# A change to a kernel

A Trainium2 kernel in raw Bass. Each change is traced through the code before it is run; then its result is given, and at the end why.

## The inputs

From the reference program:

~~~python
D_MODEL = 1024
BATCH = 1
SEQ = 256
DEPTH = 2
GRID_W = 64
CTX_LEN = 256
RET_HEADS = 4
RET_QK_HEAD = 128
RET_V_HEAD = 256
RET_QK_WIDTH = RET_HEADS * RET_QK_HEAD
RET_V_WIDTH = RET_HEADS * RET_V_HEAD
CONV_WIDTH = 1024
CONV_TAPS = 3
D_FF = 2816
CHUNK = 128
N_MOD = 9
ROPE_BASE = 10000.0
NORM_EPS = 1e-6
IN_SECTIONS = (RET_QK_WIDTH, RET_V_WIDTH, RET_QK_WIDTH, RET_V_WIDTH, CONV_WIDTH, CONV_WIDTH, CONV_WIDTH, D_MODEL, D_MODEL)
IN_WIDTH = 2 * RET_QK_WIDTH + 2 * RET_V_WIDTH + 3 * CONV_WIDTH + 2 * D_MODEL
KV_WIDTH = RET_QK_WIDTH + RET_V_WIDTH
kernel_name = "hybrid_retention_shortconv_macaron_dit"
_drawn_inputs = setup_inputs
def setup_inputs(seed: int = 0) -> dict:
    key = jax.random.key(seed)
    ks = jax.random.split(key, 20)
    def nrm(k, shape, scale=1.0):
        return jax.random.normal(k, shape, jnp.float32) * scale
    base_decay = jnp.log1p(-jnp.power(2.0, -5.0 - jnp.arange(RET_HEADS, dtype=jnp.float32)))
    return {
        "x": nrm(ks[0], (BATCH, SEQ, D_MODEL)),
        "c": nrm(ks[1], (BATCH, D_MODEL)),
        "ctx": nrm(ks[2], (BATCH, CTX_LEN, D_MODEL)),
        "c_ctx": nrm(ks[3], (D_MODEL,)),
        "norm_w": 1.0 + nrm(ks[4], (DEPTH, 3, D_MODEL), 0.05),
        "w_mod": nrm(ks[5], (DEPTH, D_MODEL, N_MOD * D_MODEL), 0.3 * D_MODEL ** -0.5),
        "b_mod": nrm(ks[6], (DEPTH, N_MOD * D_MODEL), 0.02),
        "ffn1_w_up": nrm(ks[7], (DEPTH, D_MODEL, 2 * D_FF), D_MODEL ** -0.5),
        "ffn1_w_down": nrm(ks[8], (DEPTH, D_FF, D_MODEL), D_FF ** -0.5),
        "w_in": nrm(ks[9], (DEPTH, D_MODEL, IN_WIDTH), D_MODEL ** -0.5),
        "ret_log_decay": base_decay[None, None, :] * (1.0 + nrm(ks[10], (DEPTH, 2, RET_HEADS), 0.05)),
        "conv_w": nrm(ks[11], (DEPTH, CONV_TAPS, CONV_WIDTH), CONV_TAPS ** -0.5),
        "w_ret_out": nrm(ks[12], (DEPTH, RET_V_WIDTH, D_MODEL), RET_V_WIDTH ** -0.5),
        "w_conv_out": nrm(ks[13], (DEPTH, CONV_WIDTH, D_MODEL), CONV_WIDTH ** -0.5),
        "w_out": nrm(ks[14], (DEPTH, D_MODEL, D_MODEL), D_MODEL ** -0.5),
        "ffn2_w_up": nrm(ks[15], (DEPTH, D_MODEL, 2 * D_FF), D_MODEL ** -0.5),
        "ffn2_w_down": nrm(ks[16], (DEPTH, D_FF, D_MODEL), D_FF ** -0.5),
        "final_norm_w": 1.0 + nrm(ks[17], (D_MODEL,), 0.05),
    }
def setup_inputs(seed=0):
    import zlib
    import numpy as np
    out = dict(_drawn_inputs(seed))
    spreads = {}
    factors = {'c_ctx': 3.007, 'norm_w': 2.982}
    for name, (base, spread) in spreads.items():
        noise = np.random.default_rng([zlib.crc32(name.encode()), seed]).standard_normal(out[name].shape)
        drawn = base * np.exp(spread * noise) if base else spread * noise
        out[name] = __import__('jax').numpy.asarray(drawn.astype(out[name].dtype))
    for name, factor in factors.items():
        out[name] = (out[name] * factor).astype(out[name].dtype)
    return out
~~~

## The kernel

This version passes the check below. Parts that the changes do not touch are left out, as marked.

~~~python
import math
from contextlib import ExitStack
import numpy as np
import concourse.bass as bass
from concourse import mybir
F32 = mybir.dt.float32
F32R = mybir.dt.float32r
ACT = mybir.ActivationFunctionType
ALU = mybir.AluOpType
AXX = mybir.AxisListType.X
P = 128
D = 1024
KT = D // P
NX = 256
NC = 256
DEPTH = 2
HEADS, DK, DV = 4, 128, 256
FF = 2816
JF = FF // P
# ... lines 20 to 22 left out
UW = 1024
SLOTS = 6
LEAD = 3
SECTIONS = 9
COL_K, COL_V, COL_Q, COL_G, COL_CB, COL_CC, COL_CX, COL_GR, COL_GC = (
# ... lines 28 to 34 stand in the diff
def constants():
    p = np.arange(P)
# ... lines 37 to 44 stand in the diff
    inv = (np.float32(ROPE_BASE) ** (-np.arange(n_freq, dtype=np.float32) / np.float32(n_freq))).astype(np.float32)
    pos = np.stack([tok // GRID_W, tok % GRID_W]).astype(np.float32)
    ang = pos[p // 64][:, :] * inv[p % 32][:, None]
# ... lines 48 to 56 left out
    mix[:, CM_CF:CM_CF + 512] = (q + NC - key).reshape(P, 512)
    mix[:, CM_CB:CM_CB + 512] = (NX - q + key).reshape(P, 512)
    return keep, mix
# ... lines 60 to 65 stand in the diff
class Stage:
    def __init__(self, kind, layer, T, which=0):
        self.kind, self.layer, self.T, self.which = kind, layer, T, which
        self.segs = T // NX
        self.cols = slice(0, T)
        self.split = 0
        self.halves = []
class Plan:
    def __init__(self):
        self.uses = [0] * 8
        self.stages = []
        self.u = self.o = self.pr = self.gt = self.hc = self.mix = self.score = self.ov = 0
# ... lines 78 to 84 stand in the diff
def slots_of_mods(stages):
    regions, now = [], []
    for s in stages:
# ... lines 88 to 100 left out
def plan():
    p = Plan()
    def stage(kind, layer, T, units, operands=0, which=0):
# ... lines 104 to 106 left out
        s.rows = kind in ("down", "out") and T == NX
# ... lines 108 to 121 left out
    for layer in range(DEPTH):
        last = layer == DEPTH - 1
# ... lines 124 to 147 left out
    sec, k = 2, 0
# ... lines 149 to 162 left out
    p.c_acc = p.acc(6)
    for at, s in enumerate(p.stages):
        after = p.stages[at + 1] if at + 1 < len(p.stages) else None
# ... lines 166 to 174 stand in the diff
            s.acc = [p.acc(c % 4) for c in range(4)]
            for c in range(4, s.n):
                totals(s.u + c, 1)
# ... lines 178 to 230 left out
        elif s.kind in ("down", "out"):
# ... lines 232 to 243 left out
            for n, h in order:
                p.sq += 1
                s.sq[n, h] = p.sq
                if n:
                    p.add += 1
                    s.add[n, h] = p.add
# ... lines 250 to 253 left out
                s.half_acc[0].append(p.acc(3))
            after.halves = [p.hn, p.hn + 1]
# ... lines 256 to 265 stand in the diff
            if rows and s.kind == "out" and c >= 3:
                slot = SLOTS + c - 4 if c > 3 else SLOTS + 4
            elif rows and s.kind == "up" and c in (6, 7):
                slot = SLOTS + c - 6
            elif rows and s.kind == "down" and JF - 8 <= c < JF - 4:
                slot = SLOTS + c - (JF - 8)
            p.slot[u], p.prior[u] = slot, user.get(slot)
            user[slot] = u
            uses[slot] = p.landed[u] = uses.get(slot, 0) + (32 if s.kind == "up" and slot >= SLOTS else 16)
    return p
def build(nc, x, c, ctx_in, c_ctx, norm_w, w_mod, b_mod, up1, down1, w_in, log_decay, conv_w,
          w_ret, w_conv, w_out, up2, down2, final_w, keep_in, mix_in, out):
    pl = plan()
    stages = pl.stages
    es = ExitStack()
    cursor = [1152]
    def place(name, shape, dt=F32, at=None):
        size = 4 * int(np.prod(shape[1:]))
        if at is None:
            at = cursor[0]
            cursor[0] += (size + 31) // 32 * 32
        return nc.alloc_sbuf_tensor_at(name, shape, dt, offset=at)
    H = place("H", [P, KT, 512])
    XN = place("XN", [P, KT, 2, 512], F32, cursor[0])
    Y = place("Y", [P, KT, 2, 512], F32R)
    zone = cursor[0]
# ... lines 292 to 301 left out
    DEC = place("DEC", [P, HEADS, 4, 256], F32, zone + 32768)
    O = place("O", [P, KT, 512], F32, zone + 32768 + 16384)
    ROT = place("ROT", [P, 2, HEADS, NX], F32, zone + 24576)
    KQH = place("KQH", [P, HEADS, 2, 512], F32R, zone + 32768 + 16384)
    KTT = place("KTT", [P, HEADS, 512], F32, zone + 65536)
    QTT = place("QTT", [P, HEADS, 512], F32, zone + 65536 + 8192)
    KQL = [place(f"KQL{i}", [P, HEADS, 512], F32R, zone + 65536 + 8192 * i) for i in range(2)]
    V = place("V", [P, 4, HEADS * DV], F32R, zone + 65536 + 16384)
    M = place("M", [P, KT, 2, 512], F32R, zone + 65536)
    PARTS = place("PARTS", [P, 2, 2, 512], F32, zone + 90112)
    MODRAW = [place(f"MODRAW{s}", [P, UW], F32, zone + 90112 + 4096 * s) for s in range(2)]
    WM = [place(f"WM{b}", [P, 4, GROUP], F32, zone + 4096 * b) for b in range(16)]
# ... lines 314 to 327 stand in the diff
    SQACC = place("SQACC", [P, 512])
    RB = place("RB", [P, 512])
    CV = place("CV", [P, 512])
    U = place("U", [P, 2, 258])
    MODACC = place("MODACC", [P, 2, UW])
    MT = place("MT", [P, 512])
    MR = place("MR", [P, 64])
    CK = place("CK", [P, CK_W])
    ONES = place("ONES", [P, P])
    VT = place("VT", [P, 256])
    MODS = place("MODS", [P, DEPTH * SECTIONS, 2, KT])
    AMUL = place("AMUL", [P, 2, KT])
    GATE = place("GATE", [P, 2, KT])
    SC = place("SC", [P, 2, KT])
# ... lines 342 to 348 left out
    with es:
        B = [es.enter_context(nc.psum_tensor(f"bank{i}", [P, 512], F32)) for i in range(8)]
        def sem(name):
            return es.enter_context(nc.semaphore(name))
        raw_landed = [sem(f"raw_landed{s}") for s in range(SLOTS + 5)]
        mod_landed = [sem(f"mod_landed{s}") for s in range(2)]
        drained = [sem(f"drained{b}") for b in range(8)]
# ... lines 356 to 361 left out
        ht_turned, row_done, xrow_done, xsq_done, ssb_done = (
            sem("ht_turned"), sem("row_done"), sem("xrow_done"), sem("xsq_done"), sem("ssb_done"))
        xroot_done, xinv_done, xn_left, xn_right, xn_turned, scaled, dense = (
            sem("xroot_done"), sem("xinv_done"), sem("xn_left"), sem("xn_right"), sem("xn_turned"), sem("scaled"),
            sem("dense"))
        hi_done, lo_done, unit_done, half_done, tail_added = (
            sem("hi_done"), sem("lo_done"), sem("unit_done"), sem("half_done"), sem("tail_added"))
        prod_done, ophi_done, oplo_done, mix_done = (
            sem("prod_done"), sem("ophi_done"), sem("oplo_done"), sem("mix_done"))
        sq_done, sqsum_done, ss_done, rb_done = (
            sem("sq_done"), sem("sqsum_done"), sem("ss_done"), sem("rb_done"))
        y_done, yhi_done, ylo_done, amul_done, gate_set = (
            sem("y_done"), sem("yhi_done"), sem("ylo_done"), sem("amul_done"), sem("gate_set"))
        rot_landed = [sem("k_swapped"), sem("q_swapped")]
        rope_part, rope_done = sem("rope_part"), sem("rope_done")
        kq_hi, kq_lo = sem("kq_hi"), sem("kq_lo")
        v_hi, v_lo, p_hi, p_lo = sem("v_hi"), sem("v_lo"), sem("p_hi"), sem("p_lo")
        exp_done, dec_part, dec_done = sem("exp_done"), sem("dec_part"), sem("dec_done")
        score_done, ov_done, osq_done, osum_done, on_done = (
            sem("score_done"), sem("ov_done"), sem("osq_done"), sem("osum_done"), sem("on_done"))
        hss_done, hrb_done = sem("hss_done"), sem("hrb_done")
        half_row_done, half_scaled, half_base_done = (
            sem("half_row_done"), sem("half_scaled"), sem("half_base_done"))
        mod_step, mod_fin, mod_sum, mods_ready = (
            sem("mod_step"), sem("mod_fin"), sem("mod_sum"), sem("mods_ready"))
        small_set, vec_turned, x_turned = (
            sem("small_set"), sem("vec_turned"), sem("x_turned"))
        c_turned, sc_wide, wm_used, cols_done, mods0_done = (
# ... lines 390 to 397 stand in the diff
        last_u = pl.u
        def spare(tensor, j, n):
            return tensor[:, j:j + n, :, HALF:2 * HALF]
        def strip(slot, raw=False):
            home = (S if raw else Z) if slot < SLOTS + 4 else (XN if raw else Y)
            return home, (slot - SLOTS) % 4
        def weights(u, part):
            slot = pl.slot[u]
            if slot < SLOTS:
                return (HI, LO)[part][slot][:, 0:unit_words(u)]
            home, e = strip(slot)
# ... lines 409 to 414 stand in the diff
            home, e = strip(slot)
            return home[:, 4 * e + 2 * part + kk // 4, kk // 2 % 2, at:at + P]
        def gate_row(r, c):
            return H[:, 4 * r + 2 * c:4 * r + 2 * c + 2, HALF:2 * HALF]
        def raw_weights(u):
            slot = pl.slot[u]
            if slot < SLOTS:
                return RAW[slot][:, 0:unit_words(u)]
            home, e = strip(slot, raw=True)
# ... lines 424 to 431 left out
        def drain_wait(eng, acc):
            eng.wait_ge(drained[acc.bank], acc.use)
        def bank_wait(eng, acc):
            if acc.use > 1:
                eng.wait_ge(drained[acc.bank], acc.use - 1)
# ... lines 437 to 454 left out
        def _(sp):
            def load(u, src):
                slot = pl.slot[u]
                if pl.prior[u] is not None:
                    sp.wait_ge(unit_done, pl.prior[u] + 1)
                dst = raw_weights(u)
                if slot < SLOTS:
                    dst = dst.rearrange("p (k n) -> p k n", k=src.shape[1])
                else:
                    dst = dst.rearrange("p c a n -> p (c a) n")
                    if src.shape[1] == KT:
                        for e in range(2):
                            sp.dma_start(dst[:, :, e * P:(e + 1) * P], src.rearrange("p (b e) n -> p b e n", e=2)[:, :, e, :]
                                         ).then_inc(raw_landed[slot], 16)
                        return
                    src = src.rearrange("p k (b n) -> p (k b) n", n=HALF)
                sp.dma_start(dst, src).then_inc(raw_landed[slot], 16)
            def block_of(w, k0, nk, col):
                v = w.rearrange("(k p) n -> p k n", p=P)
                return v[:, k0:k0 + nk, col:col + P]
            for t, src in enumerate((x[0], ctx_in[0])):
                sp.dma_start(XROWS[:, 2 * t:2 * t + 2, :], src.rearrange("(t p) d -> p t d", p=P)
                             ).then_inc(x_landed[t], 16)
                if t == 0:
                    sp.dma_start(CK[:], keep_in).then_inc(keep_landed, 16)
            for s in stages:
                if s.kind == "ada":
                    up_s, wu = follows(s), UP[0][0]
                    def load_mod(b):
                        g, sec, k0 = b // 4, 1 - b % 4 // 2, 4 * (b % 2)
# ... lines 485 to 506 stand in the diff
                        load(s.u + cc, block_of(w, 0, KT, (cc // 2) * P + (cc % 2) * FF))
                elif s.rows:
                    w = (w_out[s.layer] if s.kind == "out" else DOWN[s.which][s.layer])
                    for cc in range(s.n):
                        load(s.u + cc, w.rearrange("(k p) n -> p k n", p=P)[:, cc:cc + 1, :])
                elif s.kind == "down":
                    w = DOWN[s.which][s.layer]
                    for cc in range(s.n):
                        k0 = KT * (cc % 3)
                        load(s.u + cc, block_of(w, k0, min(KT, JF - k0), (cc // 3) * P))
                elif s.kind in ("k", "q", "g", "out", "conv", "gates"):
# ... lines 518 to 522 left out
                    if s.kind == "conv":
                        r = stages[stages.index(s) - 2]
                        sp.wait_ge(ov_done, r.ov + r.nO * HEADS)
                    for cc in range(s.n):
                        if s.wide and s.kind == "conv" and cc == 12:
                            sp.wait_ge(gates_set, 2)
                            sp.wait_ge(ov_done, pl.ov)
                            for i in range(2):
                                sp.dma_start(MODACC[0:1, i, :], MR[:, KT * i:KT * i + KT]).then_inc(gate_rows, 16)
# ... lines 532 to 550 left out
        def _(pe):
            mm = nc.tensor.matmul
# ... lines 553 to 646 left out
            def row_stage(s, X, operands, between=None):
                last = s.n - 5
# ... lines 649 to 679 left out
            def row_units(s, t, between=None):
# ... lines 681 to 684 left out
                for k in range(KT):
# ... lines 686 to 688 left out
                    for cc in range(4):
# ... lines 690 to 696 left out
                        if t == 1 and k == KT - 1:
                            ins.then_inc(unit_done, 1)
            def keep_clock(n, bank=6):
                for _ in range(n):
                    mm(B[bank][:, 0:P], ONES[:], ONES[:], start=True, stop=True)
            def sumsq(s, h):
# ... lines 703 to 705 left out
                mm(B[4][:, 0:HALF], ONES[:], SQACC[:, cols], start=True, stop=True).then_inc(ss_done, 1)
            pe.wait_ge(small_set, 1)
            keep_clock(16, 3)
            pe.wait_ge(keep_landed, 16)
            ident = CK[:, CK_ID:CK_ID + P]
            pe.wait_ge(c_landed, 32)
            nc.tensor.transpose(B[6][:, 0:2 * KT], CROWS[:], ident[0:2 * KT, 0:2 * KT]).then_inc(c_turned, 1)
            keep_clock(6, 3)
            for s in stages:
                T = s.T
                if s.kind == "ada":
# ... lines 717 to 756 stand in the diff
                            if half == 0:
                                bank_wait(pe, s.turn[k])
                            for t in range(2 * half, 2 * half + 2):
                                ins = nc.tensor.transpose(B[s.turn[k].bank][:, t * P:(t + 1) * P],
# ... lines 761 to 763 left out
                    bank_wait(pe, s.vec_acc)
                    pe.wait_ge(vec_landed, 16 * 5)
                    for g in range(2):
# ... lines 767 to 816 stand in the diff
                        row_units(s, 0, lambda: turn_rows(before, 1))
                        row_units(s, 1)
# ... lines 819 to 822 left out
                    for cc in range(4, s.n):
                        unit(s, cc, s.acc[cc], Y)
                elif s.kind == "q":
                    for cc in range(4):
                        unit(s, cc, s.acc[cc], Y)
                elif s.kind == "v":
                    for cc in range(8):
                        half, kp = cc // 4, cc % 4
                        u = s.u + cc
                        pe.wait_ge(lo_done, u + 1)
# ... lines 833 to 841 left out
                        ins.then_inc(unit_done, 1)
# ... lines 843 to 931 left out
                elif s.kind in ("down", "out"):
# ... lines 933 to 942 left out
                    for h, cols in enumerate(HCOLS):
                        for i, u in enumerate(tail):
                            part, to = i % pt, i // pt
# ... lines 946 to 961 left out
        def _(act):
            A = nc.scalar.activation
            split_at = [0]
            def split_upto(u):
                while split_at[0] <= min(u, last_u - 1):
                    v = split_at[0]
                    split_at[0] += 1
                    act.wait_ge(raw_landed[pl.slot[v]], pl.landed[v])
                    A(weights(v, 0), raw_weights(v), ACT.Copy).then_inc(hi_done, 1)
# ... lines 971 to 1053 left out
            def mix_load(s):
                if s.kind == "k":
                    act.wait_ge(unit_done, s.u)
# ... lines 1057 to 1059 left out
            for g, parts in enumerate((
                    ((b_mod[0], 0), (norm_w.rearrange("l i d -> (l i d)"), 72), (final_w, 120)),
                    ((b_mod[1], 0), (conv_w.rearrange("l i d -> (l i d)"), 72)))):
                for src, r in parts:
                    rows = src.rearrange("(r p) -> r p", p=P)
                    act.dma_start(VROWS[r:r + rows.shape[0], g, :], rows).then_inc(vec_landed, 16)
# ... lines 1066 to 1070 left out
            A(SC[:].rearrange("p c k -> p (c k)"), B[6][:, 0:2 * KT], ACT.Silu).then_inc(drained[6], 1)
# ... lines 1072 to 1075 left out
                    act.wait_ge(x_landed[1], 16)
                    act.wait_ge(x_summed, 1)
                A(SQOUT[t % 2][:], XROWS[:, t, :], ACT.Square, accum_out=SS4[:, t:t + 1]).then_inc(x_summed, 1)
# ... lines 1079 to 1094 stand in the diff
                                  scale=AMUL[:, h, k:k + 1]).then_inc(y0_hi, 1)
                    def h_copy(*ks):
                        for k in ks:
                            act.wait_ge(x_turned, k + 1)
                            A(H[:, k, :], B[s.turn[k].bank][:], ACT.Copy).then_inc(drained[s.turn[k].bank], 1)
# ... lines 1100 to 1122 stand in the diff
                        step(s.u + cc)
                        if cc % 2 == 0 and s.wide:
                            if j > 1:
# ... lines 1126 to 1135 left out
                        elif cc % 2 == 0:
                            act.wait_ge(unit_done, s.u + cc + 1)
                            if j > 1:
                                drain_wait(act, s.acc[2 * (j - 2) + 1])
                            A(TMP[:, o % 2, cols], B[s.acc[cc].bank][:, cols], ACT.Silu
                              ).then_inc(drained[s.acc[cc].bank], 1)
# ... lines 1142 to 1399 left out
        def _(dve):
            V_ = nc.vector
            split_at = [0]
            stored = [1]
            def split_upto(u):
                while split_at[0] <= min(u, last_u - 1):
                    v = split_at[0]
                    split_at[0] += 1
                    dve.wait_ge(hi_done, v + 1)
                    V_.tensor_tensor(weights(v, 1), raw_weights(v), weights(v, 0).bitcast(F32), ALU.subtract).then_inc(lo_done, 1)
# ... lines 1410 to 1430 left out
            def mod_store(sec):
                dve.wait_ge(mod_sum, sec - 1)
                total = B[5][:, 0:64].rearrange("p (c m r) -> p c m r", c=2, r=4)
                bias_at = VT_BMOD[sec // SECTIONS] + sec % SECTIONS * KT
                for r in range(4):
                    rows = slice(32 * r, 32 * r + 32)
# ... lines 1437 to 1529 left out
            def gate_row_dense(r, c):
                dve.wait_ge(gate_rows, 32 + 16 * 7)
                rows = MODACC[:, r, :].rearrange("p (q c a b) -> p c a b q", c=2, a=2, b=2)
                V_.tensor_copy(gate_row(r, c).rearrange("p a (b q) -> p a b q", b=2), rows[:, c, :, :, :]).then_inc(dense, 1)
            def row_residual(s, r, t, c):
                i = 2 * t + c
                acc, part = s.acc[i], PARTS[:, c, :, HALF:2 * HALF]
# ... lines 1537 to 1543 left out
            def last_residual(s, e):
                part, x = PARTS[:, 1, :, HALF:2 * HALF], xrow(1, 1)
# ... lines 1546 to 1585 left out
            def merge(s, cc, src, dst=None):
                dve.wait_ge(half_copied, s.hc + cc + 1)
                acc = s.acc[cc]
                V_.tensor_tensor(src if dst is None else dst, B[acc.bank][:, 0:HALF], src, ALU.add
                                 ).then_inc(drained[acc.bank], 1)
            def value_lo(s, half):
                for tt in range(4):
                    dve.wait_ge(v_hi, 8 * s.layer + 4 * half + tt + 1)
                    V_.tensor_tensor(VL[s.layer][half][:, :, tt, :], VR[s.layer][half][:, :, tt, :],
                                     v_half(half, tt).bitcast(F32), ALU.subtract).then_inc(v_lo, 1)
            def operand_lo(s, o, X):
                dve.wait_ge(ophi_done, o + 1)
                V_.tensor_tensor(X[:, o - s.o, 1, s.cols], TMP[:, 2 + o % 2, s.cols],
                                 X[:, o - s.o, 0, s.cols].bitcast(F32), ALU.subtract).then_inc(oplo_done, 1)
            V_.memset(ONES[:], 1.0).then_inc(small_set, 1)
            V_.memset(EPST[:], EPS).then_inc(small_set, 1)
            V_.memset(U[:], 0.0).then_inc(small_set, 1)
# ... lines 1603 to 1630 stand in the diff
                                V_.tensor_scalar(TMP[:, k % 4, cs], XN[:, k, 1, cs], AMUL[:, h, k:k + 1],
                                                 MODS[:, 0, h, k:k + 1], ALU.mult, ALU.add).then_inc(full_done, 1)
                    def y0_low(*ks):
                        for k in ks:
                            dve.wait_ge(y0_hi, 2 * k + 2)
                            dve.wait_ge(full_done, 2 * k + 2)
                            V_.tensor_tensor(Y[:, k, 1, :], TMP[:, k % 4, :], Y[:, k, 0, :].bitcast(F32), ALU.subtract
                                             ).then_inc(y0_lo, 1)
                    def xn(*ks):
                        for k in ks:
                            drain_wait(dve, s.turn[k])
                            V_.tensor_tensor(XN[:, k, 1, :], H[:, k, :], RB[:], ALU.mult).then_inc(xn_done, 1)
                    dve.wait_ge(x_landed[1], 16)
                    V_.scalar_tensor_tensor(TMP[:, 0:2, :].rearrange("p a n -> p (a n)"), XROWS[:, 3, :], 1.0, XROWS[:, 3, :],
                                            ALU.mult, ALU.mult, accum_out=SS4[:, 3:4]).then_inc(ctx_summed, 1)
                    def h_copy(*ks):
                        for k in ks:
                            dve.wait_ge(x_turned, k + 1)
                            V_.tensor_copy(H[:, k, :], B[s.turn[k].bank][:]).then_inc(drained[s.turn[k].bank], 1)
                    h_copy(2)
# ... lines 1651 to 1653 left out
                    for t in range(4):
                        V_.tensor_scalar(DIAG[:, t * P:(t + 1) * P], CK[:, CK_ID:CK_ID + P], RT4[:, t:t + 1], None,
# ... lines 1656 to 1694 stand in the diff
                        step(u)
                        if cc % 2 == 0 and s.wide:
                            merge(s, cc, TMP[:, o % 2, HALF:2 * HALF])
                        elif s.wide:
# ... lines 1699 to 1703 left out
                            V_.tensor_tensor(TMP[:, 2 + o % 2, cols], TMP[:, 2 + o % 2, HALF:2 * HALF], TMP[:, o % 2, cols],
                                             ALU.mult).then_inc(prod_done, 1)
                        elif cc % 2 == 1:
                            if cc > 1:
                                operand_lo(s, o - 1, Z)
                            dve.wait_ge(unit_done, u + 1)
                            drain_wait(dve, s.acc[cc - 1])
                            V_.tensor_tensor(TMP[:, 2 + o % 2, cols], B[s.acc[cc].bank][:, cols], TMP[:, o % 2, cols],
                                             ALU.mult).then_inc(drained[s.acc[cc].bank], 1)
# ... lines 1713 to 1789 left out
                elif s.kind == "v":
# ... lines 1791 to 1793 left out
                    at = stages.index(s)
# ... lines 1795 to 2036 left out
~~~

## The check

Each version is built for the chip and then run in the instruction-level simulator with its race detector on. The run must end, and the outputs must be finite and agree with the reference within bounds. A version can fail by a data race, a semaphore race, a deadlock, NaN or inf, wrong values, a read of memory that it has not written, or a refusal by the build. The simulator fills memory that was never written with NaN and refuses most reads of bytes that still belong to an earlier tile.

## Change 1, to the kernel above

~~~diff
--- before.py
+++ after.py
@@ -28,7 +28,7 @@
     0, 512, 1536, 2048, 3072, 4096, 5120, 6144, 7168)
 VT_BMOD = (0, 128)
 VT_NORM, VT_FINAL, VT_CONV = 72, 120, 200
-CK_ID, CK_QS, CK_COMB, CK_W = 0, 128, 256, 258
+CK_ID, CK_QS, CK_COMB, CK_W = 0, 128, 256, 260
 CM_COS, CM_SIN, CM_REL, CM_RELP, CM_RELN, CM_CF, CM_CB = (
     0, 256, 512, 1024, 1536, 2048, 2560)
 CM_W = 3072
@@ -37,8 +37,8 @@
     keep = np.zeros((P, CK_W), np.float32)
     keep[p, CK_ID + p] = 1.0
     keep[:, CK_QS:CK_QS + P] = (p[:, None] % 32 == p[None, :] % 32)
-    keep[p % 32 == 0, CK_COMB] = 1.0
-    keep[p % 32 == 1, CK_COMB + 1] = 1.0
+    for row in range(4):
+        keep[p % 32 == row, CK_COMB + row] = 1.0
     mix = np.zeros((P, CM_W), np.float32)
     tok = np.arange(NX)
     n_freq = DK // 4
@@ -60,6 +60,7 @@
 HALF = 256
 GROUP = 256
 V_SPARE = (2, 4)
+PAIRS = ((0, 2), (1, 3))
 class Acc:
     def __init__(self, bank, use):
         self.bank, self.use = bank, use
@@ -78,7 +79,7 @@
         self.hn = self.sq = self.add = self.on = self.hh = self.splits = 0
         self.pieces, self.loads, self.totals, self.stores = {}, {}, {}, {}
         self.total_acc = {}
-        self.slot, self.prior, self.landed = {}, {}, {}
+        self.slot, self.prior, self.landed, self.pair = {}, {}, {}, {}
     def acc(self, bank):
         self.uses[bank] += 1
         return Acc(bank, self.uses[bank])
@@ -166,9 +167,9 @@
         if s.kind == "ada":
             s.turn = [p.acc(b) for b in (7, 5, 6, 4, 0, 1, 2, 3)]
             s.vec_acc = p.acc(6)
-            s.rb_acc = p.acc(6)
-            s.rows = [[p.acc(4), p.acc(5)] for g in range(4)]
-            s.cols_acc = [[p.acc(6), p.acc(7)] for g in range(4)]
+            s.rb_acc = p.acc(7)
+            s.rows = [p.acc(4 + g % 2) for g in range(4)]
+            s.cols_acc = [p.acc(7 - g % 2) for g in range(4)]
             after.halves = []
         elif s.kind in ("up", "k"):
             totals(s.u, 4)
@@ -256,10 +257,16 @@
             p.hn += 2
             after.ss_acc = [p.acc(4) for _ in after.halves]
     user, uses = {}, {}
+    for i, pair in enumerate(PAIRS):
+        for e, u in enumerate(pair):
+            p.slot[u], p.prior[u], p.pair[u] = u, None, (i, e)
+        user[2 * i] = user[2 * i + 1] = pair[1]
     for s in p.stages:
         rows = s.layer == DEPTH - 1 and s.T == NX
         for c in range(s.n):
             u = s.u + c
+            if u in p.pair:
+                continue
             slot = (u + (rows and s.kind in ("up", "down"))) % SLOTS
             if s.kind in ("v", "g"):
                 slot = (V_SPARE[s.layer] + 2 + c % 4) % SLOTS
@@ -314,14 +321,16 @@
     XROWS = place("XROWS", [P, 4, D], F32, zone + 65536)
     VROWS = place("VROWS", [P, 2, P], F32, zone + 81920)
     CROWS = place("CROWS", [2 * KT, P], F32, zone + 82944)
-    ADAROWS = place("ADAROWS", [P, 2, 2, GROUP], F32, zone + 83968)
-    SCW = place("SCW", [P, KT, 32], F32, zone + 88064)
+    ADAROWS = place("ADAROWS", [P, 2, GROUP], F32, zone + 83968)
+    SCW = place("SCW", [P, KT, 2, 32], F32, zone + 88064)
     DIAG = place("DIAG", [P, 512], F32, zone + 94208)
     SQOUT = [place(f"SQOUT{t}", [P, D], F32, zone + 90112 + 4096 * t) for t in range(2)]
     S = place("S", [P, JF, 2, 512], F32, zone)
     VR, VL = [[[place(f"{n}{l}{i}", [P, 2, 4, DV], dt, cursor[0] + 4 * UW * (SLOTS * i + V_SPARE[l])) for i in range(2)]
                for l in range(DEPTH)] for n, dt in (("VR", F32), ("VL", F32R))]
     RAW = [place(f"RAW{s}", [P, UW], F32, cursor[0] + 4 * UW * s) for s in range(SLOTS)]
+    RAWP, LOP, HIP = [[place(f"{n}{i}", [P, KT, 2 * P], dt, cursor[0] + 4 * UW * (SLOTS * m + 2 * i)) for i in range(2)]
+                      for n, dt, m in (("RAWP", F32, 0), ("LOP", F32R, 0), ("HIP", F32R, 1))]
     LO = [place(f"LO{s}", [P, UW], F32R) for s in range(SLOTS)]
     HI = [place(f"HI{s}", [P, UW], F32R) for s in range(SLOTS)]
     TMP = place("TMP", [P, 4, 512])
@@ -390,8 +399,10 @@
             sem("c_turned"), sem("sc_wide"), sem("wm_used"), sem("cols_done"), sem("mods0_done"))
         x_summed, ctx_summed, x_rooted, x_inverse, diag_done, rb0_done = (
             sem("x_summed"), sem("ctx_summed"), sem("x_rooted"), sem("x_inverse"), sem("diag_done"), sem("rb0_done"))
-        xn_done, full_done, y0_hi, y0_lo = (
-            sem("xn_done"), sem("full_done"), sem("y0_hi"), sem("y0_lo"))
+        xn_done, full_done, y0_hi, y0_lo, scale_set = (
+            sem("xn_done"), sem("full_done"), sem("y0_hi"), sem("y0_lo"), sem("scale_set"))
+        pair_hi_done, pair_lo_done = sem("pair_hi_done"), sem("pair_lo_done")
+        pair_landed = [[sem(f"pair_landed{i}{g}") for g in range(4)] for i in range(2)]
         left_done, right_done, out_stored = sem("left_done"), sem("right_done"), sem("out_stored")
         block = es.enter_context(nc.Block())
         UP, DOWN = (up1, up2), (down1, down2)
@@ -409,6 +420,9 @@
             return spare(home, 4 * e + 2 * part, 2)
         def wblock(u, part, kk):
             slot = pl.slot[u]
+            if u in pl.pair:
+                i, e = pl.pair[u]
+                return (HIP, LOP)[part][i][:, kk, e * P:(e + 1) * P]
             if slot < SLOTS:
                 return (HI, LO)[part][slot][:, kk * P:(kk + 1) * P]
             at = HALF + kk % 2 * P
@@ -485,22 +499,15 @@
                         w = w_mod[0].rearrange("(k p) n -> p k n", p=P)
                         sp.dma_start(WM[b][:], w[:, k0:k0 + 4, sec * D + g * GROUP:sec * D + (g + 1) * GROUP]
                                      ).then_inc(wm_landed[b], 16)
-                    def load_up(cc):
-                        load(up_s.u + cc, block_of(wu, 0, KT, (cc // 2) * P + (cc % 2) * FF))
-                    load_mod(0)
-                    load_mod(1)
-                    load_up(0)
-                    load_mod(2)
-                    load_mod(3)
-                    load_up(1)
-                    load_mod(4)
-                    load_mod(5)
-                    load_up(2)
-                    load_mod(6)
-                    load_mod(7)
-                    load_up(3)
-                    for b in range(8, 16):
-                        load_mod(b)
+                    def load_pair(i, g):
+                        v = wu.rearrange("(k p) n -> p k n", p=P)
+                        sp.dma_start(RAWP[i][:, 2 * g:2 * g + 2, :], v[:, 2 * g:2 * g + 2, i * FF:i * FF + 2 * P]
+                                     ).then_inc(pair_landed[i][g], 16)
+                    for g in range(4):
+                        for b in range(4 * g, 4 * g + 4):
+                            load_mod(b)
+                        for i in range(2):
+                            load_pair(i, g)
                 elif s.kind == "up":
                     w = UP[s.which][s.layer]
                     for cc in range(0 if s.halves else 4, s.n):
@@ -717,40 +724,47 @@
                     up_s = follows(s)
                     def modulation(b):
                         g, sec = b // 4, 1 - b % 4 // 2
-                        acc = s.rows[g][sec]
-                        if b % 2 == 0:
+                        acc = s.rows[g]
+                        if b % 4 == 0:
                             bank_wait(pe, acc)
                         pe.wait_ge(wm_landed[b], 16)
                         for kk in range(4):
-                            ins = mm(B[acc.bank][32 * kk:32 * kk + 32, 0:GROUP], SCW[:, 4 * (b % 2) + kk, :],
-                                     WM[b][:, kk, :], start=(b % 2 == 0), stop=(b % 2 == 1),
+                            ins = mm(B[acc.bank][32 * kk:32 * kk + 32, 0:GROUP], SCW[:, 4 * (b % 2) + kk, sec, :],
+                                     WM[b][:, kk, :], start=(b % 4 == 0), stop=(b % 4 == 3),
                                      tile_position=(0, 32 * kk))
                         ins.then_inc(wm_used, 1)
-                    def columns(g, sec):
-                        acc = s.cols_acc[g][sec]
+                    def columns(g):
+                        acc = s.cols_acc[g]
                         bank_wait(pe, acc)
-                        drain_wait(pe, s.rows[g][sec])
+                        drain_wait(pe, s.rows[g])
                         for m in range(2):
-                            ins = mm(B[acc.bank][:, 2 * m:2 * m + 2], ADAROWS[:, g % 2, sec, m * P:(m + 1) * P],
-                                     CK[:, CK_COMB:CK_COMB + 2], start=True, stop=True)
+                            ins = mm(B[acc.bank][:, 4 * m:4 * m + 4], ADAROWS[:, g % 2, m * P:(m + 1) * P],
+                                     CK[:, CK_COMB:CK_COMB + 4], start=True, stop=True)
                         ins.then_inc(cols_done, 1)
-                    def first_units(ks, units):
+                    def pair_ready(done, last, g, i):
+                        if g < 3:
+                            pe.wait_ge(done, 2 * g + i + 1)
+                        else:
+                            pe.wait_ge(last, 2 * i + 2)
+                    def high_high(k, units):
+                        pe.wait_ge(y0_hi, 2 * k + 2)
                         for cc in units:
-                            if 0 in ks:
+                            if k == 0:
                                 bank_wait(pe, up_s.acc[cc])
-                                pe.wait_ge(lo_done, up_s.u + cc + 1)
-                        for k in ks:
-                            pe.wait_ge(y0_hi, 2 * k + 2)
-                            for cc in units:
-                                for w in (HI, LO):
-                                    mm(B[cc][:], w[cc][:, k * P:(k + 1) * P], Y[:, k, 0, :],
-                                       start=(k == 0 and w is HI), stop=False)
-                            pe.wait_ge(y0_lo, k + 1)
-                            for cc in units:
-                                ins = mm(B[cc][:], HI[cc][:, k * P:(k + 1) * P], Y[:, k, 1, :],
-                                         start=False, stop=(k == KT - 1))
-                                if k == KT - 1:
-                                    ins.then_inc(unit_done, 1)
+                            if k % 2 == 0:
+                                pair_ready(pair_hi_done, hi_done, k // 2, cc % 2)
+                            mm(B[cc][:], wblock(cc, 0, k), Y[:, k, 0, :], start=(k == 0), stop=False)
+                    def high_low(k, units):
+                        pe.wait_ge(y0_lo, k + 1)
+                        for cc in units:
+                            mm(B[cc][:], wblock(cc, 0, k), Y[:, k, 1, :], start=False, stop=False)
+                    def low_high(k, units):
+                        for cc in units:
+                            if k % 2 == 0:
+                                pair_ready(pair_lo_done, lo_done, k // 2, cc % 2)
+                            ins = mm(B[cc][:], wblock(cc, 1, k), Y[:, k, 0, :], start=False, stop=(k == KT - 1))
+                            if k == KT - 1:
+                                ins.then_inc(unit_done, 1)
                     for half in range(2):
                         pe.wait_ge(x_landed[half], 16)
                         for k in range(KT):
@@ -767,50 +781,40 @@
                         n = P if g == 0 else 120
                         nc.tensor.transpose(B[6][:, g * P:g * P + n], VROWS[0:n, g, :], ident[0:n, 0:n]
                                             ).then_inc(vec_turned, 1)
-                    pe.wait_ge(sc_wide, 1)
-                    modulation(0)
-                    drain_wait(pe, s.turn[0])
-                    keep_clock(3, s.turn[0].bank)
-                    modulation(1)
+                    drain_wait(pe, s.turn[7])
+                    keep_clock(3, s.turn[7].bank)
                     bank_wait(pe, s.rb_acc)
                     pe.wait_ge(diag_done, 4)
-                    mm(B[6][:], ONES[:], DIAG[:], start=True, stop=True).then_inc(rb0_done, 1)
-                    columns(0, 1)
-                    drain_wait(pe, s.turn[6])
-                    keep_clock(5, s.turn[6].bank)
+                    mm(B[s.rb_acc.bank][:], ONES[:], DIAG[:], start=True, stop=True).then_inc(rb0_done, 1)
+                    pe.wait_ge(sc_wide, 2)
+                    modulation(0)
+                    modulation(1)
+                    keep_clock(4, s.turn[7].bank)
                     modulation(2)
-                    keep_clock(3, s.turn[6].bank)
+                    keep_clock(3, s.turn[7].bank)
                     modulation(3)
-                    keep_clock(2, s.turn[6].bank)
-                    columns(0, 0)
-                    drain_wait(pe, s.turn[7])
-                    keep_clock(5, s.turn[7].bank)
-                    first_units((0, 1), (0,))
-                    modulation(4)
-                    modulation(5)
-                    first_units((0, 1), (1,))
-                    columns(1, 1)
-                    first_units((0, 1), (2,))
-                    modulation(6)
-                    modulation(7)
-                    columns(1, 0)
-                    first_units((0, 1), (3,))
-                    first_units((2,), range(4))
-                    first_units((3,), (0, 1))
-                    for b in range(8, 12):
-                        modulation(b)
-                    first_units((3,), (2, 3))
-                    columns(2, 1)
-                    columns(2, 0)
-                    for b in range(12, 16):
-                        modulation(b)
-                    first_units((4,), range(4))
-                    columns(3, 1)
-                    columns(3, 0)
-                    first_units((5,), range(4))
-                    first_units((6, 7), (0, 1))
-                    first_units((6, 7), (2,))
-                    first_units((6, 7), (3,))
+                    keep_clock(2, s.turn[7].bank)
+                    columns(0)
+                    keep_clock(6, s.turn[7].bank)
+                    for g in range(4):
+                        high_high(2 * g, range(4))
+                        if g < 3:
+                            modulation(4 * g + 4)
+                        high_low(2 * g, range(4))
+                        if g < 3:
+                            modulation(4 * g + 5)
+                        low_high(2 * g, range(4))
+                        if g < 3:
+                            modulation(4 * g + 6)
+                            modulation(4 * g + 7)
+                            high_high(2 * g + 1, range(4))
+                            columns(g + 1)
+                            high_low(2 * g + 1, range(4))
+                            low_high(2 * g + 1, range(4))
+                    for cc in range(4):
+                        high_high(KT - 1, (cc,))
+                        high_low(KT - 1, (cc,))
+                        low_high(KT - 1, (cc,))
                 elif s.kind in ("up", "k"):
                     before = stages[stages.index(s) - 1]
                     if before.kind != "ada" and before.rows:
@@ -1079,16 +1083,23 @@
             for s in stages:
                 T, cols = s.T, s.cols
                 if s.kind == "ada":
-                    def rows_out(g, sec):
-                        acc = s.rows[g][sec]
-                        act.wait_ge(wm_used, 4 * g + 4 - 2 * sec)
+                    def rows_out(g):
+                        acc = s.rows[g]
+                        act.wait_ge(wm_used, 4 * g + 4)
                         if g >= 2:
-                            act.wait_ge(cols_done, 2 * (g - 1) - sec)
-                        A(ADAROWS[:, g % 2, sec, :], B[acc.bank][:, 0:GROUP], ACT.Copy).then_inc(drained[acc.bank], 1)
+                            act.wait_ge(cols_done, g - 1)
+                        A(ADAROWS[:, g % 2, :], B[acc.bank][:, 0:GROUP], ACT.Copy).then_inc(drained[acc.bank], 1)
+                    def pair_hi(i, g):
+                        ks = slice(2 * g, 2 * g + 2)
+                        act.wait_ge(pair_landed[i][g], 16)
+                        ins = A(HIP[i][:, ks, :], RAWP[i][:, ks, :], ACT.Copy)
+                        if g < 3:
+                            ins.then_inc(pair_hi_done, 1)
+                        else:
+                            ins.then_inc(hi_done, 2)
                     def y0(*ks):
                         for k in ks:
                             act.wait_ge(mods0_done, k // 2 + 1)
-                            drain_wait(act, s.cols_acc[k // 2][0])
                             act.wait_ge(xn_done, k + 1)
                             for h, cs in enumerate(HCOLS):
                                 A(Y[:, k, 0, cs], XN[:, k, 1, cs], ACT.Identity, bias=MODS[:, 0, h, k:k + 1],
@@ -1100,23 +1111,13 @@
                     act.wait_ge(x_summed, 3)
                     act.wait_ge(ctx_summed, 1)
                     A(RT4[:], SS4[:], ACT.Sqrt, bias=EPST[:, 0:1], scale=1.0 / D).then_inc(x_rooted, 1)
-                    h_copy(0, 1, 3)
-                    rows_out(0, 1)
-                    h_copy(6)
-                    split_upto(0)
-                    rows_out(0, 0)
-                    y0(0, 1)
-                    split_upto(2)
-                    rows_out(1, 1)
-                    split_upto(3)
-                    rows_out(1, 0)
-                    y0(2, 3)
-                    rows_out(2, 1)
-                    rows_out(2, 0)
-                    y0(4)
-                    rows_out(3, 1)
-                    rows_out(3, 0)
-                    y0(5, 6, 7)
+                    h_copy(0, 3, 1, 5, 6)
+                    for g in range(4):
+                        rows_out(g)
+                        pair_hi(0, g)
+                        pair_hi(1, g)
+                        y0(2 * g, 2 * g + 1)
+                    split_at[0] = 4
                 elif s.kind == "up":
                     for cc in range(s.n):
                         j, o = cc // 2, s.o + cc // 2
@@ -1603,28 +1604,43 @@
             V_.memset(SCW[:], 0.0).then_inc(small_set, 1)
             drain_wait(dve, pl.c_acc)
             dve.wait_ge(small_set, 4)
-            V_.tensor_copy(SCW[:, :, 0:2], SC[:].rearrange("p c k -> p k c")).then_inc(sc_wide, 1)
+            for sec in range(2):
+                V_.tensor_copy(SCW[:, :, sec, 2 * sec:2 * sec + 2], SC[:].rearrange("p c k -> p k c")).then_inc(sc_wide, 1)
             for s in stages:
                 T, cols = s.T, s.cols
                 if s.kind == "ada":
-                    def mods0(g, sec):
-                        acc = s.cols_acc[g][sec]
-                        dve.wait_ge(cols_done, 2 * g + 2 - sec)
-                        at = VT_BMOD[0] + KT * sec + 2 * g
-                        def both(ap):
-                            return ap.rearrange("p (c m) -> p c m", c=1).broadcast_to([P, 2, 2])
-                        V_.tensor_tensor(MODS[:, sec, :, 2 * g:2 * g + 2],
-                                         B[acc.bank][:, 0:4].rearrange("p (m c) -> p c m", c=2),
-                                         both(VT[:, at:at + 2]), ALU.add).then_inc(drained[acc.bank], 1)
+                    def mods0(g):
+                        acc = s.cols_acc[g]
+                        dve.wait_ge(cols_done, g + 1)
+                        drain_wait(dve, s.vec_acc)
+                        bias = VT[:, VT_BMOD[0]:VT_BMOD[0] + 2 * KT].rearrange("p (s k) -> p s k", s=2)[:, :, 2 * g:2 * g + 2]
+                        total = B[acc.bank][:, 0:8].rearrange("p (m s c) -> p s c m", s=2, c=2)
+                        for sec in (1, 0):
+                            ins = V_.tensor_tensor(MODS[:, sec, :, 2 * g:2 * g + 2], total[:, sec, :, :],
+                                                   bias[:, sec:sec + 1, :].broadcast_to([P, 2, 2]), ALU.add)
+                            if sec:
+                                ins.then_inc(scale_set, 1)
+                        ins.then_inc(drained[acc.bank], 1)
+                        dve.wait_ge(scale_set, g + 1)
                         drain_wait(dve, acc)
-                        drain_wait(dve, s.vec_acc)
-                        if sec == 1:
-                            V_.scalar_tensor_tensor(AMUL[:, :, 2 * g:2 * g + 2], MODS[:, 1, :, 2 * g:2 * g + 2], 1.0,
-                                                    both(VT[:, VT_NORM + 2 * g:VT_NORM + 2 * g + 2]),
-                                                    ALU.add, ALU.mult).then_inc(mods0_done, 1)
+                        w = VT[:, VT_NORM + 2 * g:VT_NORM + 2 * g + 2].rearrange("p (c m) -> p c m", c=1).broadcast_to([P, 2, 2])
+                        V_.scalar_tensor_tensor(AMUL[:, :, 2 * g:2 * g + 2], MODS[:, 1, :, 2 * g:2 * g + 2], 1.0, w,
+                                                ALU.add, ALU.mult).then_inc(mods0_done, 1)
+                    def pair_lo(i, g):
+                        ks = slice(2 * g, 2 * g + 2)
+                        if g < 3:
+                            dve.wait_ge(pair_hi_done, 2 * g + i + 1)
+                        else:
+                            dve.wait_ge(hi_done, 2 * i + 2)
+                        ins = V_.tensor_tensor(LOP[i][:, ks, :], RAWP[i][:, ks, :], HIP[i][:, ks, :].bitcast(F32), ALU.subtract)
+                        if g < 3:
+                            ins.then_inc(pair_lo_done, 1)
+                        else:
+                            ins.then_inc(lo_done, 2)
                     def y0_full(*ks):
                         for k in ks:
-                            drain_wait(dve, s.cols_acc[k // 2][0])
+                            dve.wait_ge(mods0_done, k // 2 + 1)
+                            dve.wait_ge(xn_done, k + 1)
                             if k >= 4:
                                 dve.wait_ge(y0_lo, k - 3)
                             for h, cs in enumerate(HCOLS):
@@ -1656,39 +1672,25 @@
                                          ALU.mult).then_inc(diag_done, 1)
                     dve.wait_ge(vec_turned, 2)
                     V_.tensor_copy(VT[:, 0:248], B[6][:, 0:248]).then_inc(drained[6], 1)
-                    h_copy(4)
+                    h_copy(7, 4)
                     dve.wait_ge(rb0_done, 1)
-                    V_.tensor_copy(RB[:], B[6][:]).then_inc(drained[6], 1)
+                    V_.tensor_copy(RB[:], B[s.rb_acc.bank][:]).then_inc(drained[s.rb_acc.bank], 1)
                     drain_wait(dve, s.rb_acc)
-                    xn(0, 1)
-                    mods0(0, 1)
-                    h_copy(5, 7)
-                    split_upto(0)
-                    mods0(0, 0)
-                    y0_full(0)
-                    y0_low(0)
-                    y0_full(1)
-                    y0_low(1)
-                    split_upto(2)
-                    xn(2, 3)
-                    mods0(1, 1)
-                    split_upto(3)
-                    mods0(1, 0)
-                    y0_full(2)
-                    y0_low(2)
-                    y0_full(3)
-                    y0_low(3)
-                    xn(4, 5, 6, 7)
-                    mods0(2, 1)
-                    mods0(2, 0)
-                    y0_full(4)
-                    y0_low(4)
-                    y0_full(5)
-                    y0_low(5)
-                    mods0(3, 1)
-                    mods0(3, 0)
-                    y0_full(6, 7)
-                    y0_low(6, 7)
+                    xn(0, 1, 2, 3, 4, 5)
+                    for g in range(4):
+                        mods0(g)
+                        y0_full(2 * g)
+                        if g:
+                            pair_lo(0, g)
+                        y0_low(2 * g)
+                        if not g:
+                            pair_lo(0, g)
+                        pair_lo(1, g)
+                        y0_full(2 * g + 1)
+                        y0_low(2 * g + 1)
+                        if not g:
+                            xn(6, 7)
+                    split_at[0] = 4
                 elif s.kind == "up":
                     for cc in range(s.n):
                         u, o = s.u + cc, s.o + cc // 2
~~~

### Trace

1. The diff in order.
 - `CK_W` goes from 258 to 260, and four comb columns replace two.
 - `PAIRS` and `p.pair` are new; units 0 to 3 get fixed slots.
 - ada accounts: `rb_acc` moves to bank 7, one `rows` bank per group (4/5), one `cols_acc` per group (7/6).
 - `ADAROWS` shrinks, `SCW` grows; `RAWP`, `LOP`, `HIP` are aliased over slots 0 to 3.
 - Semaphores `scale_set`, `pair_hi_done`, `pair_lo_done` and eight `pair_landed` are added.
 - `wblock` gets a pair branch; SP's load order changes.
 - PE, ACT and DVE ada schedules are rewritten.

2. Space. `CK` rows take 1032 then 1040 bytes, and both round to 1056, so the cursor does not move. `ADAROWS` spans zone+83968 to 86016. `SCW` is 8*2*32*4 = 2048 bytes, 88064 to 90112, ending where `SQOUT0` begins. The aliases take explicit offsets.

3. Do the pair aliases match the slots? `RAW` takes explicit offsets from `cursor[0]`, so `LO` is then placed on the same bytes and `HI` six slots further. `RAWP[i]` and `LOP[i]` start at slot 2i and hold 8*256*4 = 8192 bytes, exactly two slots. `HIP[i]` with m=1 starts at `HI[2i]`. Pair 0 covers slots 0-1, pair 1 slots 2-3. Exact.

4. Are the columns right? Old unit cc took column `(cc // 2) * P + (cc % 2) * FF`. `load_pair(i, g)` takes `i*FF : i*FF + 2*P`; with pairs (0,2),(1,3), e=0 is unit i and e=1 is unit i+2. `wblock` picks `e*P`. Unit 3: i=1, e=1, column FF+128, as before.

5. Reuse of the slots. `user[0]=user[1]=2`, `user[2]=user[3]=3`. Unit 6 takes slot 0 and waits `unit_done` >= 3; units 8 and 9 wait for 4. `unit_done` rises in `low_high(7, (cc,))` for cc 0,1,2,3, so 3 means that units 0 and 2 have finished. Since units 0 to 3 skip `raw_landed`, `uses` starts at zero and unit 6 expects 16, its first increment. Both splitters resume at `split_at[0] = 4`, with `hi_done` and `lo_done` at 4 by two increments of 2. SP's up loop still starts at 4 because `after.halves = []`.

6. Can the in-place low part damage the high part? `pair_hi(i,g)` waits `pair_landed[i][g]` >= 16, each semaphore serving one DMA. `pair_lo` waits `pair_hi_done` >= 2g+i+1 (g<3), or `hi_done` >= 2i+2. ACT issues pair 0 then pair 1 in each g, giving 1,2 / 3,4 / 5,6, then 2,4. PE uses the same numbers at even k, and odd k lies in the same DMA group. Closed.

7. Modulation arithmetic. `SCW[:, :, sec, 2*sec:2*sec+2]` puts section 1 in stationary columns 2,3 and section 0 in 0,1, the rest zero. Four matmuls per tile write four quadrants of one bank. Start falls only on b%4==0, once per quadrant, so by the Trainium skill's PSUM page the clear covers the bank's written quadrant and later tiles add. Row 32kk+2*sec+c holds the partial sum. The comb matmul yields column 4m+2*sec+c, and `"p (m s c) -> p s c m"` reads exactly that. The second m's start clears only bits; m=0 has nothing more to add, so its data stays. Bias columns are 8*sec+2g, as before.

8. Bank accounts. Bank 7: turn 0 (use 1), rb (2), cols 0 (3), cols 2 (4); bank 6: c, turn 2, vec, cols 1, cols 3 (5); bank 4: turn 3, rows 0, rows 2; bank 5: turn 1, rows 1, rows 3. Drains: ACT copies turns 0,3,1,5,6 and DVE 2,7,4, all eight once. RB drains `s.rb_acc.bank`; `mods0` drains once per group on its second op; `rows_out` once. Counts agree, each next writer waiting on the prior use.

9. Does `keep_clock` on bank 3 collide? It follows `drain_wait(pe, s.turn[7])`, satisfied by DVE's `h_copy(7, 4)`. That lies behind the VT copy, whose transposes PE has already issued, so no cycle. Unit 3 later starts with start=True.

10. Same-engine hazards in `mods0`. The section-1 write raises `scale_set`, the section-0 write raises `drained`; AMUL's op waits on both and on `vec_acc`. The Vector page warns that the pipeline drain does not make a read-after-write safe; the waits are present here. ACT's `y0` lost its wait on section 0's drain, but `mods0_done` is raised by the AMUL op, issued after `drain_wait(dve, acc)`, so both MODS sections are settled. `y0_full` waits `mods0_done` and `xn_done` itself.

11. XN shares Y's bytes: `y0_low(k)` overwrites `XN[:, k, 1]`. It waits `y0_hi` and `full_done` >= 2k+2, so ACT's and DVE's reads are over. TMP[k%4] is rewritten at k>=4 after `y0_lo` >= k-3. Closed.

12. Deadlock, first trip: `columns(0)` needs rows_out(0), which needs `wm_used` 4. DVE gets cols_done 1, finishes mods0(0); ACT's y0(0,1) lets `high_high(0)` go; DVE does y0_low(0), both pair_lo, y0_low(1). `columns(1)` needs rows_out(1), after y0(1) on ACT, with `wm_used` 8 reached by modulation(7). Middle: rows_out(2) waits cols_done 1, rows_out(3) waits 2, both already passed. `columns(3)` follows `high_high(5)`; ACT runs rows_out(3) after y0(5). Last: high_high(6) waits hi_done 2 and 4, low_high(6) lo_done; xn(6,7) ran in g=0. No cycle.

13. `cols_done` now ends at 4 instead of 8. Any other wait on it would be in left-out lines; the printed waits (g+1 and g-1) fit. The total number of semaphores cannot be formed either. Increments of 2 on `hi_done` come from one engine each, in order; the Trainium skill's main page gives compute semaphores by 1, and no printed line shows a refusal of 2.

14. Weighing: no printed line leads to a failure. The riskiest access is `LOP` written over `RAWP`, with SP refilling slots 0 to 3 afterwards; `pl.prior` = 2 or 3 against ordered `unit_done` closes it. The residue is the increment of 2 and unseen waits. A pass is forecast.

Verdict before the run: it passes the check (chance of passing: 85 in 100).

### Result

The version passed the check.

## Why change 1 passed

A near version failed with a data race:

~~~text
RaceCondition: Single-core race (core 0)
WRITE(TMP_133) without proper synchronization with prior op WRITE(HIP0_119) which is Activation instruction #22, but this WRITE is only synchronized with Activation instructions through #21.
Prior Instruction I-13081 : ACT Activation wait:S[pair_landed00]>=16 out=[dt.float32r@HIP0_119_set:[[2048, 128], [1, 512]]] in=[dt.float32@RAWP0_115_set:[[2048, 128], [1, 512]], 0, 1, 0] func=ActivationFunctionType.Copy  update:S[pair_hi_done]++1
[cut]
~~~

From that version to this one:

~~~diff
--- before.py
+++ after.py
@@ -331,5 +331,5 @@
     RAW = [place(f"RAW{s}", [P, UW], F32, cursor[0] + 4 * UW * s) for s in range(SLOTS)]
     RAWP, LOP, HIP = [[place(f"{n}{i}", [P, KT, 2 * P], dt, cursor[0] + 4 * UW * (SLOTS * m + 2 * i)) for i in range(2)]
-                      for m, (n, dt) in enumerate((("RAWP", F32), ("LOP", F32R), ("HIP", F32R)))]
+                      for n, dt, m in (("RAWP", F32, 0), ("LOP", F32R, 0), ("HIP", F32R, 1))]
     LO = [place(f"LO{s}", [P, UW], F32R) for s in range(SLOTS)]
     HI = [place(f"HI{s}", [P, UW], F32R) for s in range(SLOTS)]
~~~

The easiest place to break is the placement of the three aliases. `RAW` has explicit offsets, so `LO` is placed on the same bytes from `cursor[0]`; `HI` follows six slots of 4096 bytes later, and `TMP` twelve slots later. `("RAWP", F32, 0), ("LOP", F32R, 0), ("HIP", F32R, 1)` puts `RAWP[i]` and `LOP[i]` on slots 2i and 2i+1 of `LO`, and `HIP[i]` on `HI[2i]` and `HI[2i+1]`. The in-place low part is ordered by `pair_hi_done` and `hi_done`.

The near version took m from `enumerate`, giving `LOP` 1 and `HIP` 2. `HIP0` then began at slot 12 and covered exactly the 8192 bytes of `TMP`; `HIP1` covered `SQACC`, `RB`, `CV` and the first 2048 of `U`'s 2064 bytes.

The message names a `TMP` write against the ACT copy into `HIP0` that waits on `pair_landed00`, which is `pair_hi(0, 0)`. Its 512 words per partition are `TMP[:, 0, :]`. The unsynchronized write is likely the DVE `tensor_scalar` of `y0_full(0)`, since no wait orders it behind that copy. The rule, from the code and the message: tensors placed by explicit offset share whatever bytes the arithmetic gives, and the placement orders none of their users.

The trace in hindsight. The forecast was right. Step 3 decided it: "`HIP[i]` with m=1 starts at `HI[2i]`", which is the line on which the near version differs. Steps 5 and 6 close the refill of slots 0 to 3 and the low part written over the raw words; step 11 closes the `TMP` reuse. 

Step 13 rested on left-out lines: other waits on `cols_done`, and the number of semaphores. The pass settles these for the check, together with the doubt over increments of 2 on `hi_done` and `lo_done`. It settles nothing about the chip.

To carry over. When a change adds tensors at explicit offsets over an existing pool, compute each alias's first and last byte and name the tensor that the ordinary allocator puts there, including the one just past the pool.
